# A change to a kernel

A Trainium2 kernel in Tile. Each change is traced through the code before it is run; then its result is given, and at the end why.

## The inputs

From the reference program:

~~~python
D_MODEL = 1024
BATCH = 1
SEQ = 512
DEPTH = 2
GRID_W = 64
CTX_LEN = 256
N_MIXERS = 2
N_ATTN_LAYERS = (DEPTH + 1) // 2
N_SSM_LAYERS = DEPTH // 2
HEAD_DIM = 128
N_HEADS = D_MODEL // HEAD_DIM
N_KV_HEADS = 2
KV_REP = N_HEADS // N_KV_HEADS
Q_BLOCK = 128
ROPE_THETA = 10000.0
SSM_GROUP = 16
SSM_GROUPS = D_MODEL // SSM_GROUP
SSM_STATE = 64
STEP_MIN = 1e-3
STEP_MAX = 1e-1
D_FF = 2816
CONV_W = 3
N_MOD = 6
EPS = 1e-6
kernel_name = "hybrid_attn_s5_convffn_dit"
_drawn_inputs = setup_inputs
def setup_inputs(seed: int = 0) -> dict:
    key = jax.random.key(seed)
    keys = jax.random.split(key, 32)
    counter = [0]
    def nxt():
        k = keys[counter[0]]
        counter[0] += 1
        return k
    def nrm(shape, scale):
        return jax.random.normal(nxt(), shape, jnp.float32) * scale
    D, F = D_MODEL, D_FF
    QKV = (N_HEADS + 2 * N_KV_HEADS) * HEAD_DIM
    G, N, C = SSM_GROUPS, SSM_STATE, SSM_GROUP
    n_idx = jnp.arange(N, dtype=jnp.float32)
    return {
        "x": nrm((BATCH, SEQ, D), 1.0),
        "c": nrm((BATCH, D), 1.0),
        "ctx": nrm((BATCH, CTX_LEN, D), 1.0),
        "c_ctx": nrm((D,), 1.0),
        "w_mod": nrm((DEPTH, D, N_MOD * D), 0.5 * D ** -0.5),
        "b_mod": nrm((DEPTH, N_MOD * D), 0.01),
        "g_pre_mix": 1.0 + nrm((DEPTH, D), 0.05),
        "g_post_mix": 1.0 + nrm((DEPTH, D), 0.05),
        "g_pre_ffn": 1.0 + nrm((DEPTH, D), 0.05),
        "g_post_ffn": 1.0 + nrm((DEPTH, D), 0.05),
        "w_qkv": nrm((N_ATTN_LAYERS, D, QKV), D ** -0.5),
        "q_norm_g": 1.0 + nrm((N_ATTN_LAYERS, HEAD_DIM), 0.05),
        "k_norm_g": 1.0 + nrm((N_ATTN_LAYERS, HEAD_DIM), 0.05),
        "w_o": nrm((N_ATTN_LAYERS, N_HEADS * HEAD_DIM, D), (N_HEADS * HEAD_DIM) ** -0.5),
        "ssm_lambda_re": -0.5 + nrm((N_SSM_LAYERS, 2, G, N), 0.01),
        "ssm_lambda_im": math.pi * n_idx + nrm((N_SSM_LAYERS, 2, G, N), 0.01),
        "ssm_log_step": jax.random.uniform(nxt(), (N_SSM_LAYERS, 2, G), jnp.float32,
                                           minval=math.log(STEP_MIN), maxval=math.log(STEP_MAX)),
        "ssm_b_re": nrm((N_SSM_LAYERS, 2, G, N, C), (2 * C) ** -0.5),
        "ssm_b_im": nrm((N_SSM_LAYERS, 2, G, N, C), (2 * C) ** -0.5),
        "ssm_c_re": nrm((N_SSM_LAYERS, 2, G, C, N), (2 * N) ** -0.5),
        "ssm_c_im": nrm((N_SSM_LAYERS, 2, G, C, N), (2 * N) ** -0.5),
        "ssm_d": nrm((N_SSM_LAYERS, D), 1.0),
        "w_glu_a": nrm((N_SSM_LAYERS, D, D), D ** -0.5),
        "w_glu_b": nrm((N_SSM_LAYERS, D, D), D ** -0.5),
        "w_up": nrm((DEPTH, D, 2 * F), D ** -0.5),
        "conv_w": nrm((DEPTH, CONV_W, 2 * F), CONV_W ** -0.5),
        "conv_b": nrm((DEPTH, 2 * F), 0.01),
        "w_down": nrm((DEPTH, F, D), F ** -0.5),
    }
def setup_inputs(seed=0):
    import zlib
    import numpy as np
    out = dict(_drawn_inputs(seed))
    spreads = {}
    factors = {'g_pre_mix': 3.415,
     'g_post_mix': 2.729,
     'g_post_ffn': 2.814,
     'q_norm_g': 8.0,
     'k_norm_g': 8.0,
     'ssm_lambda_re': 8.0,
     'ssm_b_re': 2.898,
     'ssm_b_im': 2.799,
     'ssm_c_re': 2.829,
     'ssm_c_im': 2.811,
     'conv_b': 8.0}
    for name, (base, spread) in spreads.items():
        noise = np.random.default_rng([zlib.crc32(name.encode()), seed]).standard_normal(out[name].shape)
        drawn = base * np.exp(spread * noise) if base else spread * noise
        out[name] = __import__('jax').numpy.asarray(drawn.astype(out[name].dtype))
    for name, factor in factors.items():
        out[name] = (out[name] * factor).astype(out[name].dtype)
    return out
~~~

## The kernel

This version passes the check below. Parts that the changes do not touch are left out, as marked.

~~~python
import math
from contextlib import ExitStack
import numpy as np
import concourse.bass as bass
import concourse.tile as tile
from concourse import mybir
from concourse.masks import make_identity
FT = mybir.dt.float32
FR = mybir.dt.float32r
BF = mybir.dt.bfloat16
I32 = mybir.dt.int32
AF = mybir.ActivationFunctionType
OP = mybir.AluOpType
AX = mybir.AxisListType
PSUM = bass.MemoryType.PSUM
DRAM = bass.MemoryType.DRAM
P = 128
D = 1024
KD = D // P
LAT = 512
CTX = 256
TOK = LAT + CTX
NT = TOK // P
NTC = CTX // P
F = 2816
NF = F // P
NH = 8
# ... lines 28 to 30 left out
G = 64
NS = 64
GC = 16
TC = 8
NCC = CTX // TC
NCL = LAT // TC
GW = 64
MODS = ((0, 1, (0, 1)), (0, 2, (0, 1)))
# ... lines 39 to 45 left out
def dap(ap, off, dims):
    return bass.AP(tensor=ap.tensor, offset=ap.offset + off, ap=[list(d) for d in dims])
# ... lines 48 to 53 left out
        self.plan, self.raw, self.hl = [], {}, {}
# ... lines 55 to 66 left out
            t = self.pool.tile([P, 1024], FT, name=f"wraw{i}", tag="raw", bufs=self.nraw)
# ... lines 68 to 86 left out
                    w = self.pool.tile([P, 2, 1024], FR, name=f"whl{i}", tag="hl", bufs=self.nhl)
# ... lines 88 to 108 left out
    def done(self, n=1, ahead=0):
# ... lines 110 to 112 left out
class Kernel:
    def __init__(self, tc, I, out):
        self.tc, self.nc, self.I, self.out = tc, tc.nc, I, out
        self.bits, self.nbank = False, 0
    def pool(self, name, side="left", space=None):
        kw = {} if space is None else {"space": space}
        if space is None:
            kw["side"] = side
        return self.tc.alloc_tile_pool(name=name, bufs=1, reuse_waits="tile", **kw)
# ... lines 122 to 150 left out
        self.dram = tc.alloc_tile_pool(name="scr", bufs=1, space=DRAM)
        self.ident = cst.tile([P, P], FT, name="ident")
# ... lines 153 to 162 left out
        self.wp = self.pool("wp")
# ... lines 164 to 174 left out
        src = self.I["w_mod"][l, k * P:(k + 1) * P, grp * 2048 + hf * 1024:grp * 2048 + (hf + 1) * 1024]
# ... lines 176 to 181 left out
        nc, I = self.nc, self.I
# ... lines 183 to 186 left out
        for half, name in ((0, lo), (1, hi)):
# ... lines 188 to 196 left out
    def mods_end(self, l, grp, acc, bg, psum, tag="aux", bufs=2, ms=(0, 1)):
# ... lines 198 to 235 left out
        nc, v, I = self.nc, self.nc.vector, self.I
# ... lines 237 to 270 left out
        t = pool.tile([P, D], FT, name="row", tag=tag, bufs=bufs)
# ... lines 272 to 306 left out
    def x_rows(self, t):
        I = self.I
# ... lines 309 to 314 left out
    def proj_block(self, tiles, act, psum, each, after=None, off=0, out=None, last=False, extra=0):
        W = self.W
# ... lines 317 to 321 left out
            acc = out(t) if out else psum.tile([P, 512], FT, name="acc", tag="acc", bufs=NT)
# ... lines 323 to 335 left out
        nc, I = self.nc, self.I
# ... lines 337 to 353 left out
        gb, t1, t2 = self.T[which]
# ... lines 355 to 375 left out
        def turn():
            p = psum.tile([P, 512], FT, name="pt", tag="aux", bufs=2)
            for h in range(nh):
                nc.tensor.transpose(p[:, h * P:(h + 1) * P], o[:, h], self.ident)
            for h in range(nh):
                d = dest[h]
                nc.scalar.activation(d[:, 0, t * P:(t + 1) * P], p[:, h * P:(h + 1) * P], AF.Copy)
                nc.vector.tensor_tensor(d[:, 1, t * P:(t + 1) * P], p[:, h * P:(h + 1) * P],
                                        d[:, 0, t * P:(t + 1) * P], op=OP.subtract)
        return turn
    def qkv(self):
        tc, nc, I = self.tc, self.nc, self.I
# ... lines 388 to 399 left out
        ps = tc.alloc_tile_pool(name="psA", bufs=1, space=PSUM, reuse_waits="tile")
        self.kv = self.pool("kv", "right")
        actp = self.pool("actA", "right")
        wk = self.pool("wkA", "right")
# ... lines 404 to 407 left out
        accs = [ps.tile([P, 512], FT, name="acc", tag="acc", bufs=NT) for _ in range(NT)]
# ... lines 409 to 418 left out
        def load(j):
            if j > 1:
                held.enter_context(tc.issue_after(self.W.last))
            for m in range(2):
                for kh in range(2):
                    if m:
                        w = self.wp.tile([P, 1024], FT, name="wm", tag="raw", bufs=5)
                    elif j < 2:
                        w = xp.tile([P, 1024], FT, name="wm", tag="wm", bufs=4)
                    else:
                        if kh == 0:
                            both = self.wp.tile([P, 2, 1024], FT, name="wm", tag="hl", bufs=4)
                        w = both[:, kh]
                    w = wm[j, m, kh] = w.rearrange("p (k n) -> p k n", k=4)
                    src = I["w_mod"][0, kh * 512:(kh + 1) * 512, m * D + 256 * j:m * D + 256 * j + 256]
                    nc.sync.dma_start(w, src.rearrange("(k p) n -> p k n", p=P))
            self.W.limit = j + 1 if j < 3 else None
            self.W.ensure(0)
# ... lines 437 to 442 left out
        held = ExitStack()
        for j in range(1, 4):
            load(j)
        last = self.W.last
# ... lines 447 to 483 left out
        def product(t, acc, j):
            for k in range(2):
                self.mm3(acc, [act[2 * j + k][:, i, t * P:(t + 1) * P] for i in range(2)],
                         [ws[j][:, i, k * 512:k * 512 + 512] for i in range(2)], j + k == 0, j == 3 and k == 1)
        def turned(j, t):
            self.transpose_norm(ps, xp, xs[t:t + 2], cols, int(t < NTC), [(act, 0, TOK, 0)], t * P, (j,))
        mods(0)
        mods_end(0)
        ws.append(self.W.take(ahead=1))
# ... lines 493 to 515 left out
        ws.append(self.W.take(ahead=1))
# ... lines 517 to 523 left out
        self.W.done(ahead=5)
# ... lines 525 to 527 left out
        tiles = list(range(NT))
        jobs = self.mods_jobs(ps, MODS[:1], "acc", NT)
# ... lines 530 to 536 left out
        for _ in jobs:
# ... lines 538 to 543 left out
    def attention(self):
        tc, nc = self.tc, self.nc
        ps = tc.alloc_tile_pool(name="psB", bufs=1, space=PSUM, reuse_waits="tile")
        wk = self.pool("wkB", "right")
# ... lines 548 to 550 left out
        OT = []
# ... lines 552 to 598 left out
        pairs = []
        for i, (h, t) in enumerate(units):
            if t == 0:
                if h == 0:
                    OT.append(self.oq.tile([P, 2, TOK], FR, name="o0"))
                else:
                    OT.append(self.qo.tile([P, 2, TOK], FR, name=f"o{h}", tag="qo", bufs=NH))
# ... lines 606 to 613 left out
        for _ in tabs:
# ... lines 615 to 619 left out
    def mods_jobs(self, psum, groups, tag, bufs):
        for l, grp, ms in groups:
            bg = self.mods_rows(l, grp)
            acc = psum.tile([P, 512], FT, name="macc", tag=tag, bufs=bufs)
            for k in range(KD):
                for hf in ms:
                    self.mods_mm(acc, k, hf, self.W.take())
                    if (k, hf) == (KD - 1, ms[-1]):
                        self.mods_end(l, grp, acc, bg, psum, tag, bufs, ms)
# ... lines 629 to 638 stand in the diff
        ss = self.small.tile([P, 2], FT, name="sp", tag="sp", bufs=4)
        for i, a in enumerate(parts):
            c = slice(i * 512, (i + 1) * 512)
            nc.scalar.activation(junk[:, c], a, AF.Square, accum_out=ss[:, i:i + 1])
            nc.vector.tensor_tensor(o[:, c], a, gates[int(t < NTC)][:, c], op=OP.mult)
        nc.vector.tensor_tensor(ss[:, 0:1], ss[:, 0:1], ss[:, 1:2], op=OP.add)
        r = self.rsqrt(self.small, ss[:, 0:1], 1, 1.0 / D, "rsp")
        def end():
            nc.vector.scalar_tensor_tensor(x, o, r, x, op0=OP.mult, op1=OP.add)
            return x, o
        return end
    def bank(self, shape, name):
        tag, bufs = self.banks[self.nbank % len(self.banks)]
        self.nbank += 1
        return self.ps.tile(shape, FT, name=name, tag=tag, bufs=bufs)
    def renorm(self, x, wk, scalar=False):
# ... lines 655 to 662 left out
    def wo(self):
        tc, nc = self.tc, self.nc
        self.ps = ps = tc.alloc_tile_pool(name="psC", bufs=1, space=PSUM, reuse_waits="tile")
# ... lines 666 to 670 left out
        wk = self.pool("wkC", "right")
# ... lines 672 to 675 left out
        gates = [self.row(wk, 0, 1, 0, lc, f"gate{lc}", 1) for lc in range(2)]
# ... lines 677 to 683 left out
        def turn(t, kps):
            self.transpose_norm(ps, late, [xn[t], xn[t + 1]], self.cols[0, 1], int(t < NTC), acts, t * P, kps)
# ... lines 686 to 691 left out
        for i, tiles in enumerate(WO):
# ... lines 693 to 701 left out
    def up_mods(self, l):
        ends = ((2, 10, 22), (8, 16))[l]
        return spread([(KD * len(x), a, b) for x, a, b in zip(UP_MODS[l], ends, ends[1:])])
    def plan_up(self, l):
        I, W, nc = self.I, self.W, self.nc
        mods = ((l_, grp, k, m) for x in UP_MODS[l] for l_, grp, m in x for k in range(KD))
        for f, n in enumerate(self.up_mods(l)):
            for c0 in (f * P, F + f * P):
                src = I["w_up"][l, :, c0:c0 + P].rearrange("(k p) n -> p k n", p=P)
# ... lines 711 to 713 left out
    def plan_down(self, l):
        for f in range(NF):
            src = self.I["w_down"][l, f * P:(f + 1) * P, :]
            self.W.add("split", lambda t, src=src: self.nc.sync.dma_start(t, src))
    def conv_cols(self, l, pool, tmp):
        nc, I = self.nc, self.I
# ... lines 720 to 728 left out
    def ffn_up(self, l, acts, side, jobs, njobs, mods, before=None):
        tc, nc, W = self.tc, self.nc, self.W
        ps = self.ps
        ns = [n for _, n in acts]
        self.hps = [self.pool(f"h{l}{i}", side) for i in range(len(acts))]
        self.wkD = wk = self.pool(f"wkD{l}", side)
        half = NF // 2
        self.h = [[p.tile([P, half, n], FT, name=f"h{n}{i}") for i in range(2)] for p, n in zip(self.hps, ns)]
        jobs = jobs()
# ... lines 738 to 740 left out
        def up(w, acc, i, these, of=None):
# ... lines 742 to 756 left out
        for f in range(NF):
            if len(acts) > 1:
                acc = [ps.tile([P, 1024], FT, name="up", tag="big", bufs=3) for _ in range(2)]
                accs = [[x[:, 0:ns[0]], x[:, ns[0]:ns[0] + ns[1]]] for x in acc]
            else:
                acc = ps.tile([P, 2, 512], FT, name="up", tag="big", bufs=3)
# ... lines 763 to 766 left out
            both = l and f < 2
# ... lines 768 to 796 left out
    def ffn_down(self, tiles, pieces, nhs, done, jobs=None, ends=3, last=False, before=None):
        W, nc, ps = self.W, self.nc, self.ps
        half = NF // 2
# ... lines 800 to 802 left out
        acc = [ps.tile([P, D], FT, name="dn", tag="big", bufs=3) for _ in tiles[len(tiles) // 4:]]
        acc = [[x[:, 0:512], x[:, 512:]] for x in acc]
# ... lines 805 to 810 left out
                    s = pool.tile([P, 2, pn], FR, name="hs", tag="hs", bufs=nhs)
# ... lines 812 to 823 left out
        def together(fs, each):
# ... lines 825 to 827 left out
            for i in range(len(tiles)):
                for f, w in zip(fs, ws):
                    down(i, f, ss[f], w)
                    if i == len(tiles) - 1:
                        W.done()
                each(i)
        together(range(3), lambda i: None)
        for f in range(3, NF - ends):
            w, s = W.take(ahead=3), parts(f)
            for i in range(len(tiles)):
# ... lines 838 to 846 stand in the diff
    def ffn0(self):
        tc, nc, v, ps = self.tc, self.nc, self.nc.vector, self.ps
        self.x2 = self.dram.tile([TOK, D], FT, name="xd1")
        self.bits = False
        src = lambda t: self.xd[t * P:(t + 1) * P, :]
        def firsts():
            mark = self.mark
            sb = self.pool("ssml")
            self.lamd = self.dram.tile([P, 2048], FT, name="lamd")
            with tc.issue_after(mark):
                nc.sync.dma_start(self.lamd, self.lam_powers(sb).rearrange("p a k b r d g -> p (a k b r d g)"))
            sb.release()
            sb = self.pool("ssmb")
            x = self.ssm_build_in(ps, sb, "aux", 2)
            with tc.issue_after(mark):
                next(x)
# ... lines 863 to 869 stand in the diff
                sb.release()
        def mods():
            for i, units in enumerate(UP_MODS[0]):
                yield from self.mods_ahead(ps, units, 2 - i)
        def rows_of(pool, lc):
            t = pool.tile([P, 3, D], FT, name=f"rows{lc}")
            for i, (l, grp, m) in enumerate(((0, 2, 1), (1, 0, 0), (1, 0, 1))):
                nc.sync.dma_start(t[:, i], dap(self.mdram[l, grp], lc * 2048 + m * 1024, [[0, P], [1, D]]))
            return [t[:, i] for i in range(3)]
        self.ffn_up(0, ((self.act[0], LAT), (self.act[1], CTX)), "left", firsts,
                    spread([(18, 2, 10), (34, 10, 21)]), mods(), self.turn_last)
        self.actp.release()
        self.actc.release()
# ... lines 883 to 891 stand in the diff
            t, x = begun.pop(0)
            x, o = x()
            if t >= NTC:
                nc.sync.dma_start(self.x2[t * P:(t + 1) * P, :], x)
            _, sh, gs = rows[int(t < NTC)]
            r = self.stats(x, wk.tile([P, D], BF, name="junk", tag="junk", bufs=1), "sx")
            nc.gpsimd.tensor_tensor(o, x, gs, op=OP.mult)
            self.mark = v.scalar_tensor_tensor(o, o, r, sh, op0=OP.mult, op1=OP.add).ins
# ... lines 900 to 909 stand in the diff
                if t == tiles[-1]:
                    end(wk, rows)
# ... lines 912 to 919 stand in the diff
        self.hps[1].release()
        sb1 = self.pool("ssmB1", "right")
        self.sb, self.xc = [sb0, sb1], xc
        su = self.su = self.pool("ssmu", "right")
# ... lines 924 to 935 stand in the diff
            next(self.mats)
# ... lines 937 to 943 stand in the diff
    def exp(self, pool, z, n, tag):
        v = self.nc.vector
        t = pool.tile([P, 4, n], FT, name="e" + tag)
# ... lines 947 to 959 left out
        v.tensor_tensor(p, p, i.bitcast(FT), op=OP.mult)
# ... lines 961 to 977 left out
    def by_dg(self, t, name, n):
        for h in range(2):
            for d in range(2):
                p0 = 64 * h + 32 * d
                self.nc.sync.dma_start(t[p0:p0 + 32], dap(self.I[name], (G * d + 32 * h) * n, [[n, 32], [1, n]]))
    def ssm_tables(self, psum, pool, tag, bufs):
        nc, v, I = self.nc, self.nc.vector, self.I
        self.tabd = [self.dram.tile([P, 4, 32, n], FT, name=f"tabd{i}") for i, n in enumerate((GC, GC, 2 * TC + 2))]
        lam = pool.tile([P, 2, NS], FT, name="lam")
# ... lines 987 to 1020 left out
        lr, li = lam[:, 0], lam[:, 1]
        den, nr, fr, fi, u = (z[:, j] for j in range(2, 7))
        g.tensor_tensor(den, lr, lr, op=OP.mult)
        g.tensor_tensor(u, li, li, op=OP.mult)
# ... lines 1025 to 1028 left out
        g.tensor_tensor(fr, nr, lr, op=OP.mult)
        g.tensor_tensor(u, ni, li, op=OP.mult)
        g.tensor_tensor(fr, fr, u, op=OP.add)
        g.tensor_tensor(fr, fr, den, op=OP.mult)
        g.tensor_tensor(fi, ni, lr, op=OP.mult)
        g.tensor_tensor(u, nr, li, op=OP.mult)
# ... lines 1035 to 1047 left out
        for j, name in enumerate(("ssm_c_re", "ssm_c_im")):
            for h in range(2):
                for d in range(2):
                    p0, n = 64 * h + 32 * d, NS * GC
# ... lines 1052 to 1057 left out
        def rows(i, r0, n, src, scale):
# ... lines 1059 to 1079 left out
        for part in range(2):
            for r in range(0, TC + 1, 4):
# ... lines 1082 to 1084 left out
                if r == TC:
                    for par in range(2):
                        hs = slice(par * NS, (par + 1) * NS)
                        v.tensor_copy(self.A[hs, part], p[hs, 64 * par:64 * par + 64])
                yield
    def table(self, pool, hd, sixteens, bufs):
# ... lines 1091 to 1094 left out
        for i, (r, swap) in enumerate(sixteens):
            for a in range(2) if swap else (0,):
                dst, src = ((slice(64 * a, 64 * a + 64), slice(64 - 64 * a, 128 - 64 * a)) if swap else (slice(0, P),) * 2)
                nc.sync.dma_start(tab[dst, i], self.tabd[r][src, hd])
        return tab, pws
    def products(self, tab, g0, ng, n, back, rows, t, t2, op):
        v = self.nc.vector
        tab, pws = tab
        def powers(j):
            y = pws[:, g0:g0 + ng, 9 * j:9 * j + n]
            return (y[:, :, ::-1] if back else y)[:, :, :, None].to_broadcast([P, ng, n, GC])
        a, b = (tab[:, r, g0:g0 + ng][:, :, None, :].to_broadcast([P, ng, n, GC]) for r in rows)
        v.tensor_tensor(t, powers(0), a, op=OP.mult)
        v.tensor_tensor(t2, powers(1), b, op=OP.mult)
# ... lines 1109 to 1115 stand in the diff
            for g4 in range(4):
                pt, t2 = (pool.tile([P, 8, TC, GC], FT, name=x, tag=x, bufs=1) for x in ("PT", "PT2"))
                self.products(tab, 8 * g4, 8, TC, d == 0, (0, 1), pt, t2, OP.add)
                ptf = pt.rearrange("p g s c -> p g (s c)")
                pb = pool.tile([P, 8, P], FT, name="Pb", tag="Pb", bufs=1)
                for h in range(2):
                    p = psum.tile([P, 512], FT, name="pP", tag=tag, bufs=bufs)
# ... lines 1123 to 1129 stand in the diff
        dm = pool.tile([P, 8, 2, GC], FT, name="dmask")
        eye = pool.tile([P, GC], FT, name="eye")
        nc.sync.dma_start(eye, self.I["diag16"])
        for q in range(4):
            nc.sync.dma_start(dm[32 * q:32 * q + 32], dap(self.I["ssm_d"], q * GC, [[0, 32], [128, 8], [64, 2], [1, GC]]))
        v.tensor_tensor(dm, dm, eye[:, None, None, :].to_broadcast([P, 8, 2, GC]), op=OP.mult)
        for d in range(2):
            tab = self.table(pool, 2 * half + d, ((0, False), (1, False), (1, True)), 1)
            if d == 0:
                ks = pool.tile([P, 4, 2, 15 * GC], FT, name="Ks", tag="Ks", bufs=1)
            for gi in range(8):
                qt = pool.tile([P, 4, TC + 1, GC], FT, name="QT", tag="QT", bufs=2)
# ... lines 1142 to 1148 stand in the diff
                    lhs = tab[0].rearrange("p r g c -> p (r g c)")[:, GC * c:GC * c + 32]
                    nc.tensor.matmul(kp[32 * q:32 * q + 32], lhs, qf[:, q, 16 * d:16 * d + P], start=True, stop=True)
                k = ks[:, gi // 2, gi % 2]
                if d == 0:
                    nc.scalar.activation(k[:, 128:240], kp[:, 16:128], AF.Copy)
                    v.tensor_tensor(k[:, 112:128], kp[:, 0:16], dm[:, 4 * half + gi // 2, gi % 2], op=OP.add)
                    yield
# ... lines 1156 to 1166 stand in the diff
        I, nc = self.I, self.nc
        for b in range(4):
            for c in range(4):
                srcs = [I[n][0].rearrange("(h c p) n -> c p h n", h=2, p=P)[c, :, :, b * 256:(b + 1) * 256]
                        for n in ("w_glu_a", "w_glu_b")]
                self.W.add("pool" if b == 0 else "split", *[
                    lambda t, j=j, src=src: nc.sync.dma_start(
                        t.rearrange("p (k h n) -> p k h n", k=2, h=2)[:, :, j, :], src)
# ... lines 1175 to 1177 left out
        for ri in range(2):
# ... lines 1179 to 1193 left out
    def lam_powers(self, pool):
# ... lines 1195 to 1200 left out
        lam = pool.tile([P, 2, 8, 4, 2, 2, 8], FT, name="lam8")
        for part in range(2):
            self.lay_powers(lam, part, pw[:, part])
        return lam
    def ssm_ahead(self, loads, rooms):
        tiles = []
        rooms = [(pool, tag, bufs) for pool, tag, bufs in rooms for _ in range(bufs)]
        for i in range(len(loads)):
# ... lines 1209 to 1223 stand in the diff
        for i, e in enumerate(engines):
            x, y = xq[:, k * i:k * i + k], src[:, k * i:k * i + k]
            nc.scalar.activation(x, y, AF.Copy) if e is nc.scalar else e.tensor_copy(x, y)
        xf = xq.rearrange("p g s c -> p g (s c)")
        for h in range(src.shape[1] // 4):
# ... lines 1229 to 1290 stand in the diff
        mr, mi = (y[:, 7, 2 * i:2 * i + 2].rearrange("p b r d g -> p b r (d g)") for y in self.lam)
        x, add, o = (y.rearrange("p b r d g -> p b r (d g)") for y in (x, add, o))
        w = pool.tile([P, 2, 2, 2, 16], FT, name="cw", tag="cw", bufs=2)
# ... lines 1294 to 1296 left out
        self.mark = v.tensor_tensor(o, w[:, 0], w[:, 1], op=OP.add).ins
    def lam_tile(self, t):
        self.nc.sync.dma_start(t, self.lamd)
        lam = t.rearrange("p (a k b r d g) -> p a k b r d g", a=2, k=8, b=4, r=2, d=2)
        self.lam = [lam[:, j] for j in range(2)]
    def ssm_contexts(self):
        nc, v, su = self.nc, self.nc.vector, self.su
        self.banks = (("aux", 2),)
        self.lam_tile(su.tile([P, 2048], FT, name="lam"))
        self.C0 = su.tile([P, 2, 2, 2, 2, 8], FT, name="C0")
        x = self.sb[1].tile([P, 2, 2048], FT, name="xcc", tag="B", bufs=1)
        xcc = x[:, 0].rearrange("p (s c) -> p s c", s=TC)
        xq = x[:, 1].rearrange("p (g s c) -> p g s c", g=16, s=TC)
        for a in range(4):
            nc.sync.dma_start(xcc[NCC * a:NCC * a + NCC],
                              dap(self.xnd, a * (D // 4), [[TC * D, NCC], [D, TC], [1, D // 4]]))
        sc = self.pool("ssmc")
        si = self.pool("ssmi")
        uc = si.tile([P, 16, 4, NCC], FT, name="uc")
# ... lines 1316 to 1326 stand in the diff
                o = self.C0[:, i] if last else sc.tile([P, 2, 2, 2, 8], FT, name="cc", tag="cc", bufs=3)
                self.ssm_carry(su, i, o, x, Bc[i][:, :, s_ + 7])
# ... lines 1329 to 1335 stand in the diff
            yield
        for _ in first:
            yield
        yield from half(1)
        si.release()
        sc.release()
    def ssm(self):
        tc, nc, v = self.tc, self.nc, self.nc.vector
        ps, W, su = self.ps, self.W, self.su
        lamR, lamI = self.lam
        up = self.pool("ssmv")
        u = up.tile([P, G, NCL], FT, name="u")
        uv = u.rearrange("p (a g) j -> p g a j", a=2)
        self.banks = (("aux", 2), ("aux", 2), ("big", 3))
# ... lines 1350 to 1367 stand in the diff
        qs = self.ssm_ahead([(self.Qd, gp, 1) for gp in range(G // 2)],
                            ((sp, "Qt", 8),))
        next(qs)
        sq = self.pool("ssmq")
        NL = NCL // 8
        def first(i):
            left = spans[2 * i:2 * i + 2]
            while left:
                for x in list(left):
                    if next(x, self) is self:
                        left.remove(x)
        def local(i):
# ... lines 1380 to 1385 stand in the diff
            li = lamI[:, :, blk].rearrange("p k r d g -> p k (r d g)")
            L = Bb[:, 1:].rearrange("p (s k) r d g -> p s k (r d g)", k=8)[:, :, 0:7]
            c = Bb[:, 0:NCL].rearrange("p (s k) r d g -> p s k r (d g)", k=8)[:, :, 0]
# ... lines 1389 to 1423 stand in the diff
        self.gT = [None] * KD
        tiles = range(LAT // P)
        accs = [ps.tile([P, 2, 512], FT, name="glu0", tag="big", bufs=3) for _ in range(2)]
# ... lines 1427 to 1433 stand in the diff
                p = self.bank([P, 4, 2, NCL], "pg")
                for t in range(4):
                    nc.tensor.transpose(p[:, t].rearrange("p a j -> p (a j)"),
                                        yg[:, 4 * th + t].rearrange("p g c -> p (g c)"), self.ident)
                for par in range(2):
                    o = self.gT[4 * par + blk]
                    oh, ol = (o[:, x].rearrange("p (j t) -> p t j", t=TC)[:, 4 * th:4 * th + 4] for x in range(2))
                    self.mark2 = nc.scalar.activation(oh, p[:, :, par], AF.Copy).ins
                    self.mark = v.tensor_tensor(ol, p[:, :, par], oh, op=OP.subtract).ins
            W.limit = None
            w = W.take(ahead=4)
            for t in tiles:
                for j in range(2):
                    a = self.gT[4 * j + blk][:, :, t * P:(t + 1) * P]
                    o = j * 512
                    self.mm3(self.glu0[t], (a[:, 0], a[:, 1]), (w[:, 0, o:o + 512], w[:, 1, o:o + 512]),
                             blk == 0 and j == 0, blk == 3 and j == 1)
# ... lines 1451 to 1465 stand in the diff
    def glu(self):
        tc, nc, v = self.tc, self.nc, self.nc.vector
        ps = self.ps
# ... lines 1469 to 1472 left out
        wk = self.pool("wkG")
# ... lines 1474 to 1476 left out
        tiles = list(range(NTC, NT))
# ... lines 1478 to 1481 left out
        def each(b, t, acc):
# ... lines 1483 to 1488 left out
            st = ss[:, :, t - NTC]
# ... lines 1490 to 1493 left out
            x = wk.tile([P, D], FT, name="px", tag="px", bufs=2)
# ... lines 1495 to 1506 left out
        def unit(ws, b, ts, done=None):
# ... lines 1508 to 1542 left out
    def ffn1(self):
# ... lines 1544 to 1547 left out
        wk = self.pool("wkE2")
        gate = self.row(wk, 1, 2, 1, 0, "gate", 1)
        def done(t, acc):
            x = self.post(t, acc, [gate], lambda t: self.x3[t * P:(t + 1) * P, :], wk, 4)
            nc.sync.dma_start(self.out[0, (t - NTC) * P:(t - NTC + 1) * P, :], x)
        self.ffn_down(range(NTC, NT), ((0, 0, LAT),), 5, done, ends=4, last=True)
# ... lines 1554 to 1569 left out
def constants():
    rows = LAT // GW
    row = np.repeat(np.arange(rows, dtype=np.float32), GW)
# ... lines 1573 to 1585 left out
def kernel(**inputs):
# ... lines 1587 to 1589 left out
    arrays, I = {}, {}
    given = {n: np.ascontiguousarray(inputs[n]) for n in _INS}
    given.update(constants())
    for n, a in given.items():
        arrays[f"in_{n}"] = a
        I[n] = nc.dram_tensor(f"in_{n}", a.shape, mybir.dt.from_np(a.dtype), kind="ExternalInput").ap()
# ... lines 1596 to 1600 left out
~~~

## The check

Each version is built for the chip and then run in the instruction-level simulator with its race detector on. The run must end, and the outputs must be finite and agree with the reference within bounds. A version can fail by a data race, a semaphore race, a deadlock, NaN or inf, wrong values, a read of memory that it has not written, or a refusal by the build. The simulator fills memory that was never written with NaN and refuses most reads of bytes that still belong to an earlier tile. Tile gives a tile its slot at its first write; tiles of one tag take their slots in the order in which the code first writes them, while other ready work may be reordered; a deadlock over slots is found when the kernel is built.

## Change 1, to the kernel above

~~~diff
--- before.py
+++ after.py
@@ -629,10 +629,14 @@
                     yield
     def post(self, *args):
         return self.post_start(*args)()[0]
-    def post_start(self, t, acc, gates, src, wk, npx=3, npo=2):
+    def post_load(self, t, src, wk, npx):
+        x = wk.tile([P, D], FT, name="px", tag="px", bufs=npx)
+        self.nc.sync.dma_start(x, src(t))
+        return x
+    def post_start(self, t, acc, gates, src, wk, npx=3, npo=2, x=None):
         nc = self.nc
-        x = wk.tile([P, D], FT, name="px", tag="px", bufs=npx)
-        nc.sync.dma_start(x, src(t))
+        if x is None:
+            x = self.post_load(t, src, wk, npx)
         o = wk.tile([P, D], FT, name="po", tag="po", bufs=npo)
         parts = acc if isinstance(acc, list) else [acc[:, 0:512], acc[:, 512:]]
         junk = wk.tile([P, D], BF, name="junk", tag="junk", bufs=1)
@@ -838,9 +842,9 @@
                 down(i, f, s, w)
             W.done()
             if jobs:
-                n, a, z = jobs[0], 6, NF - ends
-                for _ in range(n * (max(f + 1, a) - a) // (z - a) - n * (max(f, a) - a) // (z - a)):
-                    next(jobs[1], None)
+                n, a, z, job = jobs
+                for _ in range(n * (min(max(f + 1, a), z) - a) // (z - a) - n * (min(max(f, a), z) - a) // (z - a)):
+                    next(job, None)
         if before:
             before()
         together(range(NF - ends, NF), lambda i: done(tiles[i], acc[i]))
@@ -863,7 +867,7 @@
             yield
             yield from x
             sb.release()
-            self.Qd = self.dram.tile([P, G // 2, 2, 3, P], FT, name="Qd")
+            self.Qd = self.dram.tile([P, G // 2, 6, P], FT, name="Qd")
             for half in range(2):
                 sb = self.pool("ssmo")
                 yield from self.ssm_build_out(ps, sb, "aux", 2, half)
@@ -883,9 +887,10 @@
         sb0 = self.pool("ssmB0", "right")
         xc = sb0.tile([2 * NCL, TC, D // 2], FT, name="xc", tag="B", bufs=1)
         self.xnd = self.dram.tile([CTX, D], FT, name="xnd")
-        begun = []
+        begun, loaded = [], {}
         def begin(t, acc, wk, rows):
-            begun.append((t, self.post_start(t, acc, [r and r[0] for r in rows], src, wk, 2, 2)))
+            begun.append((t, self.post_start(t, acc, [r and r[0] for r in rows], src, wk, 3, 3 if rows[1] else 2,
+                                             loaded.pop(t))))
             if len(begun) > 1:
                 end(wk, rows)
         def end(wk, rows):
@@ -900,10 +905,13 @@
             if t < NTC:
                 nc.sync.dma_start(self.xnd[t * P:(t + 1) * P, :], o)
                 return
-            n, c, q = P // TC, D // 2, nc.scalar if t == NT - 1 else nc.sync
+            c, q = D // 2, nc.scalar if t == NT - 1 else nc.sync
             for a in range(2):
-                p0 = NCL * a + n * (t - NTC)
-                q.dma_start(xc[p0:p0 + n], o[:, a * c:(a + 1) * c])
+                p0 = NCL * a + t - NTC
+                q.dma_start(xc[p0:p0 + NCL - NT + NTC + 1:NT - NTC], o[:, a * c:(a + 1) * c])
+        def load(wk, tiles):
+            for t in tiles:
+                loaded[t] = self.post_load(t, src, wk, 3)
         def done_of(wk, rows, tiles):
             def done(t, acc):
                 begin(t, acc, wk, rows)
@@ -912,8 +920,9 @@
             return done
         wk = self.pool("wkE0", "right")
         rows = [rows_of(wk, i) for i in range(2)]
-        tiles = range(NTC + 1)
-        self.ffn_down(tiles, ((1, 0, CTX), (0, 0, P)), 5, done_of(wk, rows, tiles), ends=4)
+        tiles = (NTC, *range(NTC))
+        self.ffn_down(tiles, ((0, 0, P), (1, 0, CTX)), 4, done_of(wk, rows, tiles), ends=4,
+                      before=lambda: load(wk, tiles))
         wk.release()
         self.hsp.release()
         self.wkD.release()
@@ -924,12 +933,14 @@
         self.hsp = self.pool("hsc")
         self.W.fence = self.W.limit = self.glu0
         jobs = self.ssm_contexts()
+        next(jobs)
         rest = {}
         def before():
             for _ in jobs:
                 pass
             rest["wk"] = wk = self.pool("wkE1")
             rest["rows"] = [rows_of(wk, 0), None]
+            load(wk, tiles)
             self.sx = self.pool("ssmx", "right")
             self.mats = self.ssm_ahead([(self.Pd, gp, 2) for gp in range(0, G // 2, 2)],
                                        ((self.wp, "raw", 5), (self.sx, "Pt", 3)))
@@ -937,7 +948,7 @@
         tiles = range(NTC + 1, NT)
         def done(t, acc):
             done_of(rest["wk"], rest["rows"], tiles)(t, acc)
-        self.ffn_down(tiles, ((0, P, LAT),), 4, done, jobs=(30, jobs), ends=4, before=before)
+        self.ffn_down(tiles, ((0, P, LAT),), 4, done, jobs=(24, 4, 15, jobs), ends=4, before=before)
         rest["wk"].release()
         self.hsp.release()
         self.hps[0].release()
@@ -1109,7 +1120,7 @@
         v.tensor_tensor(t, t, t2, op=op)
     def ssm_build_in(self, psum, pool, tag, bufs):
         nc = self.nc
-        self.Pd = self.dram.tile([P, G // 2, 2, 2, P], FT, name="Pd")
+        self.Pd = self.dram.tile([P, G // 2, 4, P], FT, name="Pd")
         for hd in range(4):
             half, d = hd // 2, hd % 2
             tab = self.table(pool, hd, ((0, False), (0, True)), 1)
@@ -1123,7 +1134,7 @@
                     for j in range(4):
                         nc.tensor.transpose(p[:, j * P:(j + 1) * P], ptf[:, 4 * h + j], self.ident)
                     nc.scalar.activation(pb[:, 4 * h:4 * h + 4], p, AF.Copy)
-                nc.sync.dma_start(self.Pd[:, 8 * g4:8 * g4 + 8, half, d, :], pb)
+                nc.sync.dma_start(self.Pd[:, 8 * g4:8 * g4 + 8, 2 * half + d, :], pb)
                 yield
     def ssm_build_out(self, psum, pool, tag, bufs, half):
         nc, v = self.nc, self.nc.vector
@@ -1142,7 +1153,9 @@
                 t2 = pool.tile([P, 4, TC + 1, GC], FT, name="QT2", tag="QT2", bufs=1)
                 self.products(tab, 4 * gi, 4, TC + 1, d == 1, (1, 2), qt, t2, OP.subtract)
                 qf = qt.rearrange("p g t c -> p g (t c)")
-                nc.sync.dma_start(self.Qd[:, 4 * gi:4 * gi + 4, half, 1 + d, :], qf[:, :, 16 * (1 - d):16 * (1 - d) + P])
+                for r in range(2):
+                    nc.sync.dma_start(self.Qd[64 * half:64 * half + 64, 4 * gi:4 * gi + 4, 2 + 2 * r + d],
+                                      qf[64 * r:64 * r + 64, :, 16 * (1 - d):16 * (1 - d) + P])
                 kp = psum.tile([P, P], FT, name="pK", tag=tag, bufs=bufs)
                 for q in range(4):
                     c = 4 * gi + q
@@ -1156,11 +1169,11 @@
                     continue
                 nc.scalar.activation(k[:, 0:112], kp[:, 0:112], AF.Copy)
                 v.tensor_tensor(k[:, 112:128], kp[:, 112:128], k[:, 112:128], op=OP.add)
-                row = 64 * 3 * P
+                row = G // 2 * 6 * P
                 for q in range(4):
                     x = k[32 * q:32 * q + GC, 112:240]
                     nc.sync.dma_start(
-                        dap(self.Qd, ((4 * gi + q) * 2 + half) * 3 * P, [[row, GC], [GC * row, TC], [1, P]]),
+                        dap(self.Qd, ((4 * gi + q) * 6 + half) * P, [[row, GC], [GC * row, TC], [1, P]]),
                         bass.AP(tensor=x.tensor, offset=x.offset, ap=[list(x.ap[0]), [-GC, TC], [1, P]]))
                 yield
     def plan_glu(self):
@@ -1209,15 +1222,16 @@
             while len(tiles) < min(i + len(rooms), len(loads)):
                 src, gp, n = loads[len(tiles)]
                 pool, tag, bufs = rooms[len(tiles) % len(rooms)]
-                k = n * src.shape[2] * src.shape[3] * P
+                shape = [P, n, *src.shape[2:]]
+                k = math.prod(shape[1:])
                 t = pool.tile([P, 1024 if tag == "raw" else k], FT, name="Pt", tag=tag, bufs=bufs)
-                t = t[:, :k].rearrange("p (a b x n) -> p a b x n", a=n, b=2, n=P)
+                t = t[:, :k].rearrange("p (a b n) -> p a b n", a=n, n=P)
                 self.nc.sync.dma_start(t, src[:, gp:gp + n])
                 tiles.append(t)
             if i == 0:
                 yield
             yield tiles[i]
-    def ssm_turn(self, src, xq, o, engines):
+    def ssm_turn(self, src, xq, o, engines, tiles=1):
         nc, n = self.nc, len(engines)
         src = src.rearrange("p s (g c) -> p g s c", c=GC)
         k = src.shape[1] // n
@@ -1229,62 +1243,55 @@
             p = self.bank([P, 4, P], "pu")
             for j in range(4):
                 nc.tensor.transpose(p[:, j], xf[:, 4 * h + j], self.ident)
-            p = p.rearrange("p j (a c) -> p j a c", c=o.shape[-1])
+            x, y = p.rearrange("p j (a c) -> p j a c", c=o.shape[-1]), o[:, 4 * h:4 * h + 4]
+            if tiles > 1:
+                x, y = x.rearrange("p j a (c t) -> p j a t c", t=tiles), y.rearrange("p j a (t c) -> p j a t c", t=tiles)
             if h % 2:
-                last = nc.vector.tensor_copy(o[:, 4 * h:4 * h + 4], p)
+                nc.vector.tensor_copy(y, x)
             else:
-                last = nc.scalar.activation(o[:, 4 * h:4 * h + 4], p, AF.Copy)
-            yield last.ins
-    def ssm_inputs(self, mats, Bs, us, nj, pool, bufs, gps=(0, G // 2)):
+                nc.scalar.activation(y, x, AF.Copy)
+            yield
+    def ssm_inputs(self, mats, Bs, us, nj, both):
         nc = self.nc
         R = P // nj
-        pairs, waiting = [], None
-        def turn(e, gp):
-            b = self.bank([P, 2, 2, R, nj], "pb")
-            for d in range(2):
-                for ri in range(2):
-                    nc.tensor.transpose(b[:, d, ri].rearrange("p a j -> p (a j)"),
-                                        e[:, d, ri].rearrange("p a n -> p (a n)"), self.ident)
-            o = Bs(gp // 8)
-            for d in range(2):
-                x = b[:, d, :, :, ::-1] if d else b[:, d]
-                nc.scalar.activation(o[:, :, :, d, gp % 8:gp % 8 + R].rearrange("p j r g -> p r g j"), x, AF.Copy)
-        for gp in range(*gps, R):
+        pairs = []
+        for gp in range(0, G // 2, R):
             while len(pairs) < R:
                 t = next(mats)
                 pairs += [t[:, i] for i in range(t.shape[1])]
-            b = self.bank([P, 2, 2, 2, NS], "pi")
-            for par in range(2):
-                for i in range(R):
-                    nc.tensor.matmul(b[nj * i:nj * i + nj, par].rearrange("p d r n -> p (d r n)"), us(32 * par + gp + i),
-                                     pairs[i][:, par].rearrange("p d x -> p (d x)"), start=True, stop=True)
+            b = self.bank([P, R, 2, 2, nj], "pi")
+            for i in range(R):
+                for d in range(2):
+                    for ri in range(2):
+                        for par in range(2):
+                            nc.tensor.matmul(b[64 * par:64 * par + 64, i, d, ri],
+                                             pairs[i][:, 2 * par + d, 64 * ri:64 * ri + 64],
+                                             us(32 * par + gp + i), start=True, stop=True)
             pairs = pairs[R:]
-            e = pool.tile([P, 2, 2, 2, NS], FT, name="pe", tag="pe", bufs=bufs)
-            nc.scalar.activation(e.rearrange("p d r a n -> p a d r n"), b, AF.Copy)
-            if waiting:
-                turn(*waiting)
-                yield waiting[1]
-            waiting = e, gp
-        turn(*waiting)
-        yield waiting[1]
+            o = Bs(gp // 8)
+            for d in range(2):
+                x = b[:, :, d, :, ::-1] if d else b[:, :, d]
+                x, y = x.rearrange("p g r j -> p r g j"), o[:, :, :, d, gp % 8:gp % 8 + R].rearrange("p j r g -> p r g j")
+                if d and both(gp):
+                    nc.vector.tensor_copy(y, x)
+                else:
+                    nc.scalar.activation(y, x, AF.Copy)
+            yield gp
     def ssm_spans(self, pool, B, blk):
         nc, v = self.nc, self.nc.vector
         nb, ns = B.shape[1], B.shape[2] // 8
-        lr, li = (x[:, 0, blk:blk + nb].rearrange("p b r d g -> p b (r d g)") for x in self.lam)
-        L = B.rearrange("p b (s k) r d g -> p b s k (r d g)", k=8)
-        Lr = B.rearrange("p b (s k) r d g -> p b s k r (d g)", k=8)
-        shape = [P, nb, ns, 32]
+        lr, li = (x[:, 0, blk:blk + nb].rearrange("p b r d g -> p b r (d g)") for x in self.lam)
+        L = B.rearrange("p b (s k) r d g -> p b s k r (d g)", k=8)
+        shape = [P, nb, ns, 2, 16]
+        lr, li = (x[:, :, None].to_broadcast(shape) for x in (lr, li))
         for k in range(1, 8):
             t1 = pool.tile(shape, FT, name="t1", tag="t1", bufs=2)
             t2 = pool.tile(shape, FT, name="t2", tag="t2", bufs=2)
+            v.tensor_tensor(t1, L[:, :, :, k - 1], lr, op=OP.mult)
             for b in range(nb):
-                nc.gpsimd.tensor_tensor(t2[:, b].rearrange("p s (r x) -> p s r x", r=2), Lr[:, b, :, k - 1, ::-1],
-                                li[:, b].rearrange("p (r x) -> p r x", r=2)[:, None].to_broadcast([P, ns, 2, 16]),
-                                op=OP.mult)
-            v.tensor_tensor(t1, L[:, :, :, k - 1], lr[:, :, None].to_broadcast(shape), op=OP.mult)
+                v.tensor_tensor(t2[:, b], L[:, b, :, k - 1, ::-1], li[:, b], op=OP.mult)
             v.tensor_tensor(L[:, :, :, k], L[:, :, :, k], t1, op=OP.add)
-            e = nc.gpsimd if ns == 8 and blk >= 2 else v
-            self.mark = e.tensor_tensor(L[:, :, :, k], L[:, :, :, k], t2, op=OP.add).ins
+            self.mark = v.tensor_tensor(L[:, :, :, k], L[:, :, :, k], t2, op=OP.add).ins
             yield
     def ssm_carry(self, pool, i, o, x, add):
         v = self.nc.vector
@@ -1316,11 +1323,11 @@
         mats = self.ssm_ahead([(self.Pd, gp, 2) for gp in range(0, G // 2, 2)], ((si, "Pt", 3),))
         next(mats)
         yield
-        for _ in self.ssm_turn(xcc, xq, uc, (nc.scalar, nc.scalar, nc.scalar, nc.scalar)):
+        for _ in self.ssm_turn(xcc, xq, uc, (nc.scalar,) * 4):
             yield
         Bc = [sc.tile([P, 2, NCC, 2, 2, 8], FT, name=f"Bc{i}") for i in range(2)]
         def half(i):
-            yield from self.ssm_spans(su, Bc[i], 2 * i)
+            yield from self.ssm_spans(sc, Bc[i], 2 * i)
             x = Bc[i][:, :, 7]
             for s_ in range(8, NCC, 8):
                 last = s_ == NCC - 8
@@ -1329,7 +1336,8 @@
                 x = o
                 yield
         first = half(0)
-        for gp in self.ssm_inputs(mats, lambda b: Bc[b // 2][:, b % 2], lambda g: uc[:, g % 16, g // 16], NCC, si, 1):
+        for gp in self.ssm_inputs(mats, lambda b: Bc[b // 2][:, b % 2], lambda g: uc[:, g % 16, g // 16], NCC,
+                                  lambda gp: False):
             if gp >= 12:
                 next(first, None)
                 next(first, None)
@@ -1350,18 +1358,19 @@
         xq = self.sb[1].tile([P, 4, 8, TC, GC], FT, name="xq", tag="B", bufs=1)
         for b in range(4):
             for _ in self.ssm_turn(self.xc[:, :, b * P:(b + 1) * P], xq[:, b], uv[:, 8 * b:8 * b + 8],
-                                   (nc.scalar, nc.vector)):
+                                   (nc.scalar, nc.vector), NT - NTC):
                 pass
-        B = [x.tile([P, 2, NCL + 1, 2, 2, 8], FT, name="B", tag="B", bufs=1) for x in self.sb]
+        B = [x.tile([P, 2, NCL + 1, 2, 2, 8], FT, name="B", tag="B", bufs=1) for x in (self.sb[0], up)]
         for i in range(2):
             nc.scalar.activation(B[i][:, :, 0], self.C0[:, i], AF.Copy)
-        spans = [self.ssm_spans(su, B[b // 2][:, b % 2:b % 2 + 1, 1:], b) for b in range(4)]
         sp = self.pool("ssms")
-        for gp in self.ssm_inputs(self.mats, lambda b: B[b // 2][:, b % 2, 1:], lambda g: u[:, g], NCL, self.sx, 1):
-            for b in range((gp + 2) // 8):
+        st = self.pool("ssmt")
+        spans = [*(self.ssm_spans(st, B[0][:, b:b + 1, 1:], b) for b in range(2)), self.ssm_spans(st, B[1][:, :, 1:], 2)]
+        for gp in self.ssm_inputs(self.mats, lambda b: B[b // 2][:, b % 2, 1:], lambda g: u[:, g], NCL,
+                                  lambda gp: gp < 16):
+            for b in range(min((gp + 2) // 8, 2)):
                 next(spans[b], None)
-                if b == (gp + 2) // 8 - 1:
-                    next(spans[b], None)
+                next(spans[b], None)
         self.sx.release()
         W.behind, W.fence, W.limit = (self.mark,), None, self.glu0 + 4
         W.ensure(self.glu0 + 4)
@@ -1380,6 +1389,9 @@
             for s_ in range(NL - 1):
                 o = B[i][:, :, 8 * s_ + 8]
                 self.ssm_carry(su, i, o, B[i][:, :, 8 * s_], o)
+        zs = [sq.tile([P, NL, 8, 32], FT, name=f"z{i}") for i in range(2)]
+        for z in zs:
+            v.memset(z[:, :, 0], 0.0)
         def states(blk):
             Bb = B[blk // 2][:, blk % 2]
             lr = lamR[:, :, blk].rearrange("p k r d g -> p k (r d g)")
@@ -1389,35 +1401,37 @@
             x = sq.tile([P, NL, 2, 16], FT, name="cx", tag="cx", bufs=2)
             nc.scalar.activation(x, c[:, :, ::-1], AF.Copy)
             shape = [P, NL, 7, 32]
-            t3 = sq.tile(shape, FT, name="t3", tag="t3", bufs=1)
-            t4 = sq.tile(shape, FT, name="t4", tag="t4", bufs=1)
-            cf, csf = (y.rearrange("p s r x -> p s (r x)")[:, :, None, :].to_broadcast(shape) for y in (c, x))
-            nc.gpsimd.tensor_tensor(t3, csf, li[:, None, 0:7].to_broadcast(shape), op=OP.mult)
-            v.tensor_tensor(t4, cf, lr[:, None, 0:7].to_broadcast(shape), op=OP.mult)
-            v.tensor_tensor(L, L, t4, op=OP.add)
-            v.tensor_tensor(L, L, t3, op=OP.add)
-            SA = sq.tile([P, 2, 8, 2, NCL], FT, name="SA", tag="SA", bufs=2)
-            for par in range(2):
-                hs = slice(64 * par, 64 * par + 64)
-                for ri in range(2):
-                    for d in range(2):
-                        o = SA[64 * ri:64 * ri + 64, par, :, d]
-                        nc.scalar.activation(o[:, :, ::-1] if d else o,
-                                             Bb[hs, 0:NCL, ri, d].rearrange("p j g -> p g j"), AF.Copy)
-            return SA
-        def outputs(blk, SA):
+            def product(t, m, y):
+                y = y.rearrange("p s r x -> p s (r x)")[:, :, None, :].to_broadcast(shape)
+                v.tensor_tensor(t, y, m[:, None, 0:7].to_broadcast(shape), op=OP.mult)
+            t = sq.tile(shape, FT, name="t3", tag="t3", bufs=1)
+            product(t, lr, c)
+            v.tensor_tensor(L, L, t, op=OP.add)
+            z = zs[blk % 2]
+            product(z[:, :, 1:], li, x)
+            z = z.rearrange("p s k (r d g) -> p (s k) r d g", r=2, d=2)
+            S = sq.tile([P, NCL, 2, 8], FT, name="S", tag="S", bufs=2)
+            for d in range(2):
+                y = Bb[:, 0:NCL, :, d]
+                self.mark = v.tensor_tensor(S[:, ::-1] if d else y, y, z[:, :, :, d], op=OP.add).ins
+            return S
+        def outputs(blk, S):
+            Bb = B[blk // 2][:, blk % 2, 0:NCL]
             yg = sq.tile([P, TC, 8, GC], FT, name="yg", tag="yg", bufs=2)
             for gh in range(2):
                 gq = 2 * blk + gh
                 y = self.bank([P, 4, P], "py")
                 for i in range(4):
-                    gp = 4 * gq + i
-                    t = next(qs)
-                    for par in range(2):
-                        o, g8 = y[64 * par:64 * par + 64, i], 4 * gh + i
-                        nc.tensor.matmul(o, u[:, 32 * par + 4 * gq + i], t[:, 0, par, 0], start=True, stop=False)
-                        nc.tensor.matmul(o, SA[:, par, g8, 0], t[:, 0, par, 1], start=False, stop=False)
-                        nc.tensor.matmul(o, SA[:, par, g8, 1], t[:, 0, par, 2], start=False, stop=True)
+                    t, g8 = next(qs)[:, 0], 4 * gh + i
+                    halves = [slice(64 * par, 64 * par + 64) for par in range(2)]
+                    for par, hs in enumerate(halves):
+                        nc.tensor.matmul(y[hs, i], u[:, 32 * par + 4 * gq + i], t[:, par], start=True, stop=False)
+                    for ri in range(2):
+                        for d in range(2):
+                            for hs in halves:
+                                x = S[hs, :, ri, g8] if d else Bb[hs, :, ri, 0, g8]
+                                nc.tensor.matmul(y[hs, i], x, t[hs, 2 + 2 * ri + d],
+                                                 start=False, stop=ri + d == 2)
                 nc.scalar.activation(yg[:, :, 4 * gh:4 * gh + 4, :].rearrange("p t g c -> p g t c"),
                                      y.rearrange("p g (t c) -> p g t c", t=TC), AF.Gelu_apprx_tanh)
             return yg
@@ -1427,7 +1441,7 @@
         self.glu0 = [accs[t // 2][:, t % 2] for t in tiles]
         def turned(blk, yg):
             if blk % 2 == 0:
-                g = self.sb[blk // 2].tile([P, 2, 2, 2, LAT], FR, name="gT", tag="B", bufs=1)
+                g = self.sb[1 - blk // 2].tile([P, 2, 2, 2, LAT], FR, name="gT", tag="B", bufs=1)
                 for i in range(4):
                     self.gT[4 * (i % 2) + blk + i // 2] = g[:, i // 2, i % 2]
             for th in range(2):
@@ -1451,15 +1465,13 @@
             W.done()
         first(0)
         local(0)
-        SA = [states(0), states(1)]
         for blk in range(4):
-            if blk == 1:
+            if blk == 2:
                 first(1)
                 local(1)
-            turned(blk, outputs(blk, SA[blk]))
-            if 1 <= blk < 3:
-                SA.append(states(len(SA)))
+            turned(blk, outputs(blk, states(blk)))
         sq.release()
+        st.release()
         sp.release()
         up.release()
         su.release()
~~~

### Trace

1. Hunks in order.
 - `post_load` split out of `post_start`; tag `px`.
 - `ffn_down` jobs become `n, a, z, job`.
 - `Qd` is now [P,32,6,P], `Pd` [P,32,4,P].
 - `begin` takes preloaded `x`, with `px` 3 and `po` 3 or 2; `xc` rows are written with partition step 4.
 - First `ffn_down` tiles are (2,0,1), pieces swapped, `nhs` 4; the second gets an early `next(jobs)` and `jobs=(24, 4, 15, jobs)`.
 - `Qd` writers and `ssm_ahead` shapes change; `ssm_turn` gets `tiles`.
 - `ssm_inputs` multiplies straight into the transposed layout, without tag `pe`.
 - `ssm_spans` drops gpsimd; its `t1`/`t2` move to `sc` and `st`.
 - `B[1]` moves to `up`; `gT` swaps pools.
 - `states` returns `S`; `outputs` uses K=64 matmuls.

2. Loads. First pass: `load(wk, tiles)` fills 3 `px` slots for tiles 2,0,1 and `loaded.pop(t)` takes them in order 2,0,1. Second pass: tiles 3,4,5, again 3 slots in a fresh pool. Can `end` miss the last tile? `tiles[-1]` is 1, then 5, each the last index `together` passes. The other callers of `post_start` pass no `x` and load for themselves. Closed.

3. Pieces. With ((0,0,P),(1,0,CTX)), the latent 128 columns come first and tile 2 is index 0. The mapping inside `down` is left out; pieces and tiles were reordered alike. `acc` uses `tiles[0:]`, legal on a tuple. Four `hs` tiles are live in `together(range(18, 22))`, and there are four slots, the setting the second call already had.

4. Jobs. f=3 gives 0; f=4 gives 24*1//11 = 2; f=14 brings the total to 24; f=15 to 17 give 0 through `min`. `before` drains the rest. The early `next(jobs)` opens `ssmc` and `ssmi` above `hsc`, as the lazy start also did. Its `xnd` rows were written in the first pass. Closed.

5. `xc`. For t=2, a=0 the slice is 0:61:4, 16 rows; for t=5, a=1 it is 67:128:4, last row 127. Every row 64a+4c+t' is covered once, holding token block 16t'+c. Step 4 lies in dim 0 of a DMA operand. In `ssm_turn`, column 64a+4c+t' goes to `t c` position 16t'+c, so `u` is in token order. `x` folds to (j a), t, c and `y` to j, a, (t c): three free dims each.

6. DRAM tables. Old `Pd[.., half, d]` is new index 2*half+d; the reader uses `2 * par + d`. `Qd`: the kernel block goes to ((gp*6)+half)*P with `row` = 32*6*128, matching the tile; 16 by 8 rows cover all 128 partitions. The state block writes rows 64*half.. of index 2+2r+d from `qf[64r:64r+64]`; the reader takes `t[hs, 2 + 2 * ri + d]`. All six indices are filled: indices 0 and 1 once per half, indices 2 to 5 in both partition halves. Widths k = 768 and 1024 are unchanged.

7. `ssm_inputs`. `b` is R*4*nj = 512 fp32, one bank. Each output has 64 partitions at 64*par, M=64, and every matmul is its own start/stop. Can a later `start=True` spoil an earlier result? It clears bits, not data, and nothing accumulates here. Partition 64*par+n equals the old transposed place. Reversal of j for d=1 is kept. The copy runs before the yield, so at gp=6 groups 0 to 7 are in `B[0]`, when the first span starts; for contexts gp=12 has 16 groups in.

8. `ssm_spans`. For nb=2, `L[:, :, :, k-1]` is b, s, r, x, where r and x are contiguous and fold to 3 free dims; the swapped product runs per b with s, r, x. Products match the old ones. `spans[2:4]` is a one-entry list covering blocks 2 and 3; `first(1)` runs it before `local(1)` and `states(2)`. Only `min(...,2)` spans are stepped earlier.

9. `states`. The carry sits at index 8s, and `L` is 8s+1..8s+7. `z[:, :, 0]` is memset once and `product` writes only `z[:, :, 1:]`, so it stays zero. `L += lr*c`, then for d=0 `Bb` is updated in place by z, and for d=1 `S[:, ::-1]` gets `y + z`. Is `S` for d=0 ever needed? `S` has no d dim and `outputs` reads `Bb[.., 0, g8]` when d=0. Every row of `S` is written, 64 by 2 by 8. Each sum equals the old two-term sum.

10. Slots. `xc` in `sb[0]` is read by all turns before `B[0]`. `xq` in `sb[1]` is consumed before `gT` at blk 0. At blk 2 `gT` takes `sb[0]`; the last readers of `B[0]` are the matmuls of `outputs(1)`, written earlier. No cycle: block 2 uses `B[1]` in `up`.

11. Space at `sq`, in bytes: `su` 8192+512+1024 = 9728; `up` 16384+16640 = 33024; `sp` 24576; `st` 8192; `sq` 16384+7168+2048+8192+8192 = 41984; `wp` with 5 and 4 slots 53248; `sb` 33024. The sum is 203776. The Trainium skill gives about 208 KiB = 212992 usable, leaving 9216 for the constant and small pools, whose lines are mostly left out; `ident` takes 512. Nothing printed exceeds the limit, though this is narrow.

12. `outputs` in PSUM. `y` is one bank. Per i: two K=128 starts, on quadrants 0-1 and 2-3, then eight K=64 matmuls alternating halves. Does the second start clear the first group's bits? The zero region is bank × written quadrants, so no; the next i starts after `stop` at ri=d=1. Do row tiles 0 and 64 collide? The Trainium skill's PSUM page measures the row-tile collision within one bank × quadrant, and here row tile 64*par always writes partitions 64*par.., different quadrants. AWS's wording there is stricter (different row tiles may not share a bank), so this remains the riskiest access. Within one half the K=128 and K=64 matmuls share array rows, and matmuls complete in program order.

13. Moved engines: the dropped gpsimd work now runs on VectorE, legal for SBUF; the d=1 copies read a single PSUM input. ACT and VectorE touch one `pi` bank, which Tile serializes.

14. Weighing: indices, slots and accumulation all close. The residual risks are the row tiles sharing `y`'s bank, closed by `y[hs, i]` keeping each in its own quadrants, and the 9216 spare bytes. The forecast is a pass.

Verdict before the run: it passes the check (chance of passing: 70 in 100).

### Result

The version passed the check. It also gave the right result on a Trainium2 chip.

## Why change 1 passed

A near version deadlocked:

~~~text
DeadlockException: Deadlock detected!
Tile whl200_11241 (needed by I-11242, InstActivation from kernel.py::93) is waiting for a slot of tag 'hl' of pool 'wp' (bufs=4); all of that tag's slots are held by whl196_10875, whl197_10878, whl198_10881, whl199_10884.
Tile wraw205_11244 (needed by I-11245, InstDMACopy from kernel.py::1186) is waiting for a slot of tag 'raw' of pool 'wp' (bufs=5); all of that tag's slots are held by wraw200_11072, wraw201_11075, wraw202_11078, wraw203_11081, wraw204_11084.
Tile gT_11053 (needed by I-11059, InstActivation from kernel.py::1452) is waiting for a slot of tag 'B' of pool 'ssmB0' (bufs=1); all of that tag's slots are held by B_10448.
[cut]
~~~

From that version to this one (the hunks that bear on the fault; 3 others are left out):

~~~diff
--- before.py
+++ after.py
@@ -1360,5 +1361,5 @@
                                    (nc.scalar, nc.vector), NT - NTC):
                 pass
-        B = [x.tile([P, 2, NCL + 1, 2, 2, 8], FT, name="B", tag="B", bufs=1) for x in self.sb]
+        B = [x.tile([P, 2, NCL + 1, 2, 2, 8], FT, name="B", tag="B", bufs=1) for x in (self.sb[0], up)]
         for i in range(2):
             nc.scalar.activation(B[i][:, :, 0], self.C0[:, i], AF.Copy)
@@ -1439,5 +1442,5 @@
         def turned(blk, yg):
             if blk % 2 == 0:
-                g = self.sb[blk // 2].tile([P, 2, 2, 2, LAT], FR, name="gT", tag="B", bufs=1)
+                g = self.sb[1 - blk // 2].tile([P, 2, 2, 2, LAT], FR, name="gT", tag="B", bufs=1)
                 for i in range(4):
                     self.gT[4 * (i % 2) + blk + i // 2] = g[:, i // 2, i % 2]
~~~

The easiest place to break is the slot of `gT`. `outputs` now takes its forward state straight from `B`: `x = S[hs, :, ri, g8] if d else Bb[hs, :, ri, 0, g8]`. So `B[0]` stays live through `outputs(1)`, which is written after `turned(0)`.

In the near version both `B` tiles came from `self.sb`, and `turned(0)` put `gT` in `self.sb[blk // 2]`, which is `ssmB0`. The message says the same: `gT_11053` waits for tag 'B' of `ssmB0`, held by `B_10448`, which is `B[0]`, since the near version makes its first `B` tile in `self.sb[0]`. The waits on 'hl' and 'raw' in `wp` are likely the same stall, since the glu weights are used with `gT`. The message is cut, so the link that closes the cycle back to `outputs(1)` is not printed.

Here `B[1]` comes from `up`, and `gT` takes `self.sb[1 - blk // 2]`. At block 0 it gets `sb[1]`, whose last tenant `xq` is consumed when `u` is built. At block 2 it gets `sb[0]`, after `outputs(1)`, the last reader of `B[0]`. The rule, from the code and the message: with `bufs=1`, a tile's first write waits for the former tile's last access.

The trace in hindsight. The forecast was right. Step 10 decided it: it names `outputs(1)` as last reader of `B[0]` and places `gT` after it at block 2. Step 11 recounts to 203776 bytes, with 9216 spare; the constant and small pools, mostly left out, still had to fit. Step 3 rests on left-out lines for `down` and for how `parts` fills `hs` per piece. The build and run settle the space and slot doubts. The correct result on the chip, not the simulator, answers step 12 on the row tiles sharing the `y` bank.

To carry over. When a change makes a later stage read a tile directly that used to be copied out, find that tile's new last reader and check that the next tile written in its one-slot tag comes after it.
